# A change to a kernel

A Trainium2 kernel in raw Bass. Each change is traced through the code before it is run; then its result is given, and at the end why.

## The inputs

From the reference program:

~~~python
D_MODEL = 1024
BATCH = 1
SEQ = 256
DEPTH = 2
GRID_W = 64
CTX_LEN = 256
BRANCH_WIDTH = D_MODEL // 2
N_BRANCH = 3
HEAD_DIM = 64
NA_HEADS = BRANCH_WIDTH // HEAD_DIM
NA_KH_MAX = 8
NA_KW = 16
ROPE_THETA = 10000.0
NEG_INF = -1e30
POOL_WINDOWS = (2, 4, 8, 16)
POOL_GROUPS = len(POOL_WINDOWS)
POOL_GROUP_DIM = BRANCH_WIDTH // POOL_GROUPS
HY_ORDER = 2
HY_SHORT = 3
HY_EMB_DIM = 33
HY_FILTER_HIDDEN = 64
HY_MIN_DECAY = math.log(1e-2) / 0.3
HY_MAX_DECAY = math.log(1e-2) / 1.5
N_EXPERTS = 16
N_GROUPS = 4
EXPERTS_PER_GROUP = N_EXPERTS // N_GROUPS
TOP_K = 2
EXPERT_FF = D_MODEL // 2
N_MOD = 6
RMS_EPS = 1e-6
POOL_OFF = 3 * BRANCH_WIDTH
HY_OFF = POOL_OFF + BRANCH_WIDTH
GATE_OFF = HY_OFF + (HY_ORDER + 1) * BRANCH_WIDTH
IN_WIDTH = GATE_OFF + N_BRANCH * D_MODEL
kernel_name = 'hybrid_natten_pool_hyena_moe_dit'
~~~

## The kernel

This version passes the check below. Parts that the changes do not touch are left out, as marked.

~~~python
from contextlib import ExitStack
import concourse.bass as bass
from concourse import mybir
P = 128
D = 1024
DK = D // P
SEQ = 256
CTX = 256
NT = SEQ + CTX
DEPTH = 2
BW = D // 2
BK = BW // P
HEADS = 8
DH = 64
GRID = 64
KW = 16
E_N = 16
FF = 512
# ... lines 19 to 24 left out
HY_O = 2
# ... lines 26 to 37 stand in the diff
OUT_C = 4
# ... lines 39 to 44 stand in the diff
C_SB = C_TAP + NTAP * 12
C_SKIP = C_SB + 12
C_FILT = C_SKIP + HY_O * BK
C_N = C_FILT + 3
# ... lines 49 to 53 left out
def build(nc, a, out):
    ctx = ExitStack()
    with ctx:
        def sb(name, shape, dt=F32):
            return ctx.enter_context(nc.sbuf_tensor(name, shape, dt))
        def sem(name):
            return ctx.enter_context(nc.semaphore(name))
        def sems(name, n=DEPTH):
            return [sem(f"{name}{i}") for i in range(n)]
        def both(name):
            return [sem(name)] * DEPTH
        def tcols(l):
            return NT if l == 0 else SEQ
        def streams(l):
            return 2 if l == 0 else 1
        h_rows = [nc.dram_tensor(f"h_rows{l}", [NT, D], F32).ap() for l in range(DEPTH)]
        y_rows = [nc.dram_tensor(f"y_rows{l}", [E_N * tcols(l), D], F32).ap() for l in range(DEPTH)]
# ... lines 71 to 83 stand in the diff
        csil = sb("csil", [P, DK, 32])
        slot0 = sb("slot0", [P, E_N])
        tok_id = sb("tok_id", [P, 4])
        par = [sb(f"par{l}", [P, C_N]) for l in range(DEPTH)]
# ... lines 88 to 100 stand in the diff
            return mix[:, o:o + n]
        ys = area(0, 6144).rearrange("p (n c t) -> p n c t", n=3, c=BK)
# ... lines 103 to 105 left out
        kT = area(6144, 2048).rearrange("p (c t) -> p c t", c=BK)
        vtok = area(8192, 2048).rearrange("p (j f) -> p j f", j=4)
# ... lines 108 to 114 stand in the diff
        fw1 = area(3328, 64)[0:HY_E, :]
        fw2 = area(3392, 64)[0:HY_H, :]
        fhid = area(3456, 3 * 256).rearrange("p (i t) -> p i t", i=3)
        fpm = area(4352, 2048).rearrange("p (i j c) -> p i j c", i=2, j=2)
        fraw = area(6400, 2048).rearrange("p (i j c) -> p i j c", i=2, j=2)
# ... lines 120 to 127 stand in the diff
        ypool = work[:, 2048:4096].rearrange("p (c t) -> p c t", c=BK)
        zt = work[:, 0:1024].rearrange("p (j c) -> p j c", j=2)
        hy_y = work[:, 1024:3072].rearrange("p (f c) -> p f c", f=4)
        hy_t = work[:, 3072:4096].rearrange("p (i c) -> p i c", i=2)
# ... lines 132 to 137 stand in the diff
        pT_s = area(10240, 3072).rearrange("p (i k t) -> p i k t", i=2, k=6)
# ... lines 139 to 148 left out
        hg = area(8192, 2048).rearrange("p (i d) -> p i d", i=2)
        heT = area(10240, 2048).rearrange("p (i k t) -> p i k t", i=2, k=DK)
        hid = area(12288, 1024).rearrange("p (i f) -> p i f", i=2)
# ... lines 152 to 158 stand in the diff
        bank = [ctx.enter_context(nc.psum_tensor(f"bank{i}", [P, 512], F32)) for i in range(8)]
        s_ld = sem("constants_loaded")
# ... lines 161 to 166 stand in the diff
        s_cs = sem("c_silu")
        f_p = both("filter_pe")
        f_d = both("filter_dve")
# ... lines 170 to 174 left out
        n_sq = sem("norm_squares")
        n_mm = sem("norm_sums")
        n_a = sem("norm_mean")
        n_s = sem("norm_root")
        n_x = sem("norm_scaled")
        n_h = sem("norm_modulated")
        j_pe = sems("proj_products")
        j_c = sems("conv_centre")
        j_d = sems("proj_taken_dve")
        j_a = sems("proj_taken_act")
# ... lines 185 to 188 left out
        y_f = sems("spectrum_ready")
# ... lines 190 to 195 stand in the diff
        b_fix = sems("bias_masked")
# ... lines 197 to 204 left out
        g_pe = sems("merge_products")
        g_t = sems("gate_tanh")
        g_d = sems("merge_taken")
# ... lines 208 to 251 left out
        e_c = sem("final_copied")
        e_s = sem("output_stored")
# ... lines 254 to 257 left out
        def chunk_src(l, i):
# ... lines 259 to 268 left out
            i -= MERGE_C
# ... lines 270 to 284 stand in the diff
                if l:
                    sp.wait_ge(z_x[l - 1], 16)
                sp.dma_start(w3s, a["hy_w3"][l]).then_inc(s_ldl[l], 16)
                sp.dma_start(decay, a["decay"]).then_inc(s_ldl[l], 16)
                sp.dma_start(fz, a["filter_in"]).then_inc(s_ldl[l], 16)
                sp.dma_start(fw1, a["hy_w1"][l]).then_inc(s_ldl[l], 16)
# ... lines 291 to 323 stand in the diff
                        put(at + 2 + h, h, wu, s, h, 4)
                    for h in range(2):
                        put(at + 4 + h, 2 + h, wd, s - 1, h, 2)
                with sp.Fori(0, 7) as i:
                    step(2 * i + 1)
# ... lines 329 to 335 stand in the diff
                with sp.If(most > P):
                    with sp.Fori(0, tcols(l) // P - 1) as r:
                        with sp.Fori(0, E_N) as e:
                            b = r * E_N + e
                            gu = [a[n][l].rearrange("e (k p) n -> p e k n", p=P) for n in ("w_gate_e", "w_up_e")]
                            dn = a["w_down_e"][l].rearrange("e (k p) n -> p e k n", p=P)
# ... lines 342 to 352 stand in the diff
            sp.wait_ge(e_c, 4)
            sp.dma_start(out[0, P:2 * P, :], htok[:, 1, :]).then_inc(e_s, 16)
            sp.wait_ge(e_s, 32)
        @block.gpsimd
        def _(pool):
# ... lines 358 to 369 stand in the diff
                pool.dma_start(slot_tok[l].rearrange("(p x) o -> p (x o)", p=P), zero_ids).then_inc(q_zd[l], 16)
# ... lines 371 to 411 left out
                with pool.If(most > P):
                    with pool.Fori(0, (nt - 1) * E_N) as b:
# ... lines 414 to 418 left out
                        pool.dma_start(y_rows[l][bass.ds(b * P + E_N * P, P), :], yb[:, 0, :]).then_inc(v_s[l], 16)
# ... lines 420 to 425 left out
        def _(pe):
            mm = nc.tensor.matmul
            tp = nc.tensor.transpose
            def norm_pe(inst, cols):
                for k in range(DK):
# ... lines 431 to 441 stand in the diff
                        last = mm(bank[5 + g % 2][:, 2 * c:2 * c + 2], mrow[:, g % 2, c * P:(c + 1) * P], sel2[:],
                                  start=True, stop=True)
                    last.then_inc(m_co[l], 1)
                def mod(g):
                    if g >= 2:
                        pe.wait_ge(m_tk[l], 12 * l + g - 1)
                    for h in range(2):
                        slot = (2 * g + h) % RS
                        pe.wait_ge(ring_full[slot], full_at(base + 2 * g + h))
# ... lines 451 to 453 left out
                        last.then_inc(ring_used, 1)
# ... lines 455 to 476 left out
                mm(bank[0][0:HY_H, 0:SEQ], fw1, fz, start=True, stop=True).then_inc(f_p[l], 1)
# ... lines 478 to 481 left out
                mm(bank[1][0:HY_H, 0:SEQ], fw2, fhid[0:HY_H, 1, :], start=True, stop=True).then_inc(f_p[l], 1)
# ... lines 483 to 492 left out
                for g in range(6, 12):
# ... lines 494 to 530 stand in the diff
                       ).then_inc(pw_pe[l], 1)
                pe.wait_ge(j_a[l], 16)
                pe.wait_ge(pw_a[l], 4 * l + BK)
                n = 0
                for o in range(HY_O):
                    for s in range(S):
# ... lines 537 to 546 left out
                        if n:
                            pe.wait_ge(y_m[l], 2 * n)
# ... lines 549 to 622 left out
                with pe.Fori(0, 3) as n:
# ... lines 624 to 663 stand in the diff
                for j in range(nt):
                    for k in range(DK):
                        last = mm(bank[6][:, j * E_N:(j + 1) * E_N], hT[:, k, j * P:(j + 1) * P], wrt[:, k, :],
# ... lines 667 to 687 left out
                xb = base + PRE_C
                pe.wait_ge(t_ev[l], 2 * nt)
                def rows_t(par_, e, owed):
                    for i in range(2):
                        for k in range(4):
                            last = tp(bank[i][:, k * P:(k + 1) * P], hg[:, par_, (4 * i + k) * P:(4 * i + k + 1) * P],
                                      ident)
                            if owed and i + k == 0:
                                last.then_inc(ring_used, 1)
                    last.then_inc(x_tr[l], 1)
                def gate_up(par_, s, idx, slots):
                    pe.wait_ge(x_ha[l], 16 * l + s + 1)
                    pe.wait_ge(x_hd[l], 16 * l + s + 1)
# ... lines 701 to 709 stand in the diff
                    pe.wait_ge(x_hid[l], 16 * l + s + 1)
                    for k in range(FK):
                        last = tp(bank[4][:, k * P:(k + 1) * P], hid[:, par_, k * P:(k + 1) * P], ident)
                        if owed and k == 0:
                            last.then_inc(ring_used, 1)
                    last.then_inc(x_ht[l], 1)
# ... lines 716 to 726 stand in the diff
                        last.then_inc(x_y[l] if h else ring_used, 1)
                def fulls(off):
                    return [full_at(xb + off + i) for i in range(6)]
                for e in range(2):
# ... lines 731 to 735 left out
                    if e == 0:
# ... lines 737 to 743 stand in the diff
                    if more:
                        pe.wait_ge(x_g[l][1 - par_], 16 * ((s + 1) // 2 + 1) if isinstance(s, int) else
# ... lines 746 to 758 left out
                pe.nop().then_inc(ring_used, 1)
                pe.wait_ge(q_ix[l], l + 1)
                most = pe.value_load(cnt_u[0:1, 0:1], min_val=0, max_val=NT)
                with pe.If(most > P):
                    pe.nop().then_inc(v_done[l], 1)
                    with pe.Fori(0, (nt - 1) * E_N) as b:
# ... lines 765 to 770 left out
                        pe.wait_ge(v_d[l], b * 6 + 2)
# ... lines 772 to 778 stand in the diff
                        for k in range(FK):
# ... lines 780 to 782 left out
                        pe.wait_ge(v_wd[l], b * 16 + 16)
# ... lines 784 to 790 stand in the diff
                        pe.nop().then_inc(v_done[l], 1)
# ... lines 792 to 802 left out
            pe.wait_ge(n_h, 5 * DK)
# ... lines 804 to 809 left out
        def _(act):
            A = nc.scalar.activation
            def norm_act(inst, cols, nstream):
                if inst:
                    l = (inst - 1) // 2
                    act.wait_ge(o_d[l] if inst % 2 else z_x[l], 8 * nstream if inst % 2 else 16)
                for k in range(DK):
                    if k >= 2:
                        act.wait_ge(n_mm, inst * DK + k - 1)
                    A(sqb[:, k % 2, 0:cols], xT[:, k, 0:cols], ACT.Square).then_inc(n_sq, 1)
                act.wait_ge(n_a, inst + 1)
                A(nrm[:, 1, 0:cols], nrm[:, 0, 0:cols], ACT.Sqrt).then_inc(n_s, 1)
                for k in range(DK):
                    act.wait_ge(n_x, inst * DK + k + 1)
                    if inst == 4:
                        A(hT[:, k, 0:cols], hT[:, k, 0:cols], ACT.Identity, scale=fin_g[:, k:k + 1]).then_inc(n_h, 1)
                        continue
                    w = inst % 2
                    for s in range(nstream):
                        v = hT[:, k, s * SEQ:(s + 1) * SEQ]
# ... lines 830 to 836 stand in the diff
                S = streams(l)
# ... lines 838 to 861 stand in the diff
                        A(qT[:, g - 16, 0:T], b[:, 0:T], ACT.Copy, scale=DH ** -0.5).then_inc(j_a[l], 1)
                    elif g < 24:
                        A(kT[:, g - 20, :], b[:, :], ACT.Copy).then_inc(j_a[l], 1)
                    else:
                        h, j = divmod(g - 24, 4)
                        A(vtok[:, j, h * 256:(h + 1) * 256], b[:, 0:256], ACT.Copy).then_inc(j_a[l], 1)
# ... lines 868 to 871 left out
                for n in range(2 * S):
                    if n:
                        act.wait_ge(y_f[l], 4 * n)
                    for j in range(2):
                        act.wait_ge(y_tp[l], 2 * n + j + 1)
                        A(zt[:, j, :], bank[4 + j][:, :], ACT.Copy).then_inc(y_zt[l], 1)
# ... lines 878 to 887 left out
                def evac(h):
# ... lines 889 to 901 left out
                    A(qT[p0:p0 + DH, c, 0:T], bank[7][p0:p0 + DH, 0:T], ACT.Copy).then_inc(a_o[l], 1)
                act.wait_ge(y_z[l], 2 * S * BK)
                exps(0)
                for h in range(HEADS):
                    evac(h)
# ... lines 907 to 917 stand in the diff
                A(rt[:, 1, 0:nt * E_N], bank[6][:, 0:nt * E_N], ACT.Exp, scale=-1.0).then_inc(q_ex[l], 1)
# ... lines 919 to 927 left out
                def tanh(par_, s):
                    act.wait_ge(x_gu[l], 16 * l + s + 1)
                    A(thb[:, par_, :], bank[2][:, :], ACT.Tanh, scale=0.5).then_inc(x_th[l], 1)
# ... lines 931 to 970 left out
            for j in range(2):
                for i in range(2):
                    act.wait_ge(e_t, 2 * j + i + 1)
                    A(htok[:, j, i * 512:(i + 1) * 512], bank[2 * j + i][:, :], ACT.Copy).then_inc(e_c, 1)
        @block.vector
        def _(dve):
# ... lines 977 to 982 left out
            def norm_dve(inst, cols):
                dve.wait_ge(n_mm, (inst + 1) * DK)
                V.tensor_scalar(nrm[:, 0, 0:cols], bank[7][:, 0:cols], 1.0 / D, EPS, ALU.mult, ALU.add).then_inc(n_a, 1)
                dve.wait_ge(n_s, inst + 1)
                link(V.reciprocal(nrm[:, 2, 0:cols], nrm[:, 1, 0:cols]))
                link(V.tensor_tensor(nrm[:, 3, 0:cols], nrm[:, 2, 0:cols], nrm[:, 2, 0:cols], ALU.mult))
                link(V.scalar_tensor_tensor(nrm[:, 3, 0:cols], nrm[:, 0, 0:cols], -0.5, nrm[:, 3, 0:cols],
# ... lines 990 to 997 stand in the diff
# ... lines 998 to 1000 left out
            for l in range(DEPTH):
                T = tcols(l)
# ... lines 1003 to 1066 left out
                for g in range(12):
                    dve.wait_ge(j_c[l], g + 1)
                    dst = hv[:, g, 0:T] if g < 4 else hx[:, (g - 4) // 4, g % 4, 0:T]
                    dst = dst.rearrange("p (s t) -> p s t", t=SEQ)
                    src = bank[g % 4][:, 0:T].rearrange("p (s t) -> p s t", t=SEQ)
# ... lines 1072 to 1078 left out
                for c in range(BK):
# ... lines 1080 to 1084 left out
                    src, dst = ps_a, ps_b
                    for i in range(c):
# ... lines 1087 to 1090 left out
                        src, dst = dst, src
# ... lines 1092 to 1102 left out
                for o in range(HY_O):
                    for s in range(S):
                        if n:
                            dve.wait_ge(y_i[l], BK * n)
                        for h in range(2):
# ... lines 1108 to 1120 left out
                            last.then_inc(y_m[l], 1)
                            dve.wait_ge(y_m[l], 2 * n + h + 1)
                        for c in range(BK):
# ... lines 1124 to 1128 left out
                            V.tensor_tensor(z, hy_t[:, 0, 0:SEQ], hx[:, o, c, s * SEQ:(s + 1) * SEQ], ALU.mult
# ... lines 1130 to 1135 stand in the diff
                        dve.wait_ge(r_pe[l], 8 * l + u + 1)
                        link(V.tensor_tensor(rtmp[:, 0, :], bank[6 + u % 2][:, 0:SEQ], rope[:, 1, :], ALU.mult))
                        link(V.tensor_tensor(rtmp[:, 1, :], src[:, c, 0:SEQ], rope[:, 0, :], ALU.mult))
                        V.tensor_tensor(dst[:, c, :], rtmp[:, 0, :], rtmp[:, 1, :], ALU.add).then_inc(r_d[l], 1)
                        dve.wait_ge(r_d[l], 8 * l + u + 1)
                units = units_of[l]
                U = len(units)
# ... lines 1143 to 1149 stand in the diff
                        dve.wait_ge(a_sc[l], h * U + i + 1)
# ... lines 1151 to 1173 left out
                V.memset(merged, 0.0).then_inc(g_d[l], 2)
                dve.wait_ge(g_d[l], 2)
                with dve.Fori(0, 3) as n:
                    for m in range(DK):
                        dve.wait_ge(g_t[l], n * DK + (m + 1))
                        dve.wait_ge(g_pe[l], n * (2 * DK) + (2 * m + 2))
                        dve.wait_ge(g_d[l], n * DK + (m + 2))
                        V.scalar_tensor_tensor(mtmp[:, 0:T], gate_t[:, m % 2, 0:T], 1.0, bank[2 + m % 2][:, 0:T],
                                               ALU.add, ALU.mult).then_inc(dve_c, 1)
                        dve.wait_ge(dve_c, n * DK + (chain[0] + m + 1))
# ... lines 1184 to 1189 stand in the diff
                        v = xT[:, m, s * SEQ:(s + 1) * SEQ]
# ... lines 1191 to 1323 left out
def shape_constants():
# ... lines 1325 to 1355 left out
    idx = np.arange(P) % 32
# ... lines 1357 to 1360 left out
    c["colmask"] = np.tile(np.where(ok, 0.0, -1e30), (2, 1))
    edge = np.ones((BK, 16))
# ... lines 1363 to 1380 left out
def kernel(x, c, ctx, c_ctx, norm1_g, norm2_g, w_mod, b_mod, w_in, rpb, pool_w, pool_scale,
# ... lines 1382 to 1386 left out
    def cols(v):
# ... lines 1388 to 1403 left out
    r, q, slot, k = np.ix_(range(2), range(GRID), range(6), range(GRID))
# ... lines 1405 to 1422 left out
~~~

## The check

Each version is built for the chip and then run in the instruction-level simulator with its race detector on. The run must end, and the outputs must be finite and agree with the reference within bounds. A version can fail by a data race, a semaphore race, a deadlock, NaN or inf, wrong values, a read of memory that it has not written, or a refusal by the build. The simulator fills memory that was never written with NaN and refuses most reads of bytes that still belong to an earlier tile.

## Change 1, to the kernel above

~~~diff
--- before.py
+++ after.py
@@ -26,12 +26,15 @@
 EPS = 1e-6
 RPB_W = 2 * KW - 1
 F32 = mybir.dt.float32
+F32R = mybir.dt.float32r
 U32 = mybir.dt.uint32
 ALU = mybir.AluOpType
 ACT = mybir.ActivationFunctionType
 AX = mybir.AxisListType
-RS = 6
+RS = 3
 RW = 2048
+WS = 4
+AHEAD = 2
 MOD_C = 24
 IN_C = 14
 MERGE_C = 18
@@ -39,6 +42,8 @@
 PRE_C = MOD_C + IN_C + MERGE_C + OUT_C
 EXP_C = 6 * E_N
 LAYER_C = PRE_C + EXP_C
+HALVES = 2 * (IN_C + 2 * MERGE_C // 3 + OUT_C)
+DIRECT_C = LAYER_C - HALVES // 2
 C_G1, C_G2, C_BMOD = 0, 8, 16
 C_PS = C_BMOD + MOD_T
 C_TAP = C_PS + BK
@@ -71,13 +76,14 @@
         slot_tok = [nc.dram_tensor(f"slot_tok{l}", [E_N * NT, 1], F32).ap() for l in range(DEPTH)]
         ring = sb("ring", [P, RS, RW])
         xT = sb("xT", [P, DK, NT])
-        hT = sb("hT", [P, DK, NT])
+        h_hi = sb("h_hi", [P, DK, NT], F32R)
+        h_lo = sb("h_lo", [P, DK, NT], F32R)
+        w_hi = sb("w_hi", [P, WS, DK, P], F32R)
+        w_lo = sb("w_lo", [P, WS, DK, P], F32R)
         dft_f = sb("dft_f", [P, 2, 512])
         dft_i = sb("dft_i", [P, 4, SEQ])
         square = sb("square", [P, 4, P])
         ident, perm, tri, ones = (square[:, i, :] for i in range(4))
-        rope = sb("rope", [P, 2, SEQ])
-        colmask = sb("colmask", [P, GRID])
         edge = sb("edge", [P, BK, 16])
         nyq = sb("nyq", [P, 2])
         sel2 = sb("sel2", [P, 2])
@@ -88,13 +94,12 @@
         fin_g = sb("fin_g", [P, DK])
         cc = sb("cc", [P, 3, DK * 2])
         poolw = sb("poolw", [P, BK, P])
-        wrt = sb("wrt", [P, DK, E_N])
         rbias = sb("rbias", [P, E_N])
         mods = sb("mods", [P, MOD_T, 2])
         gs = sb("gs", [P, 2, DK, 2])
         half_gate = sb("half_gate", [P, DK, 2])
         small = sb("small", [P, 16])
-        MIX = 26624
+        MIX = 22528
         mix = sb("mix", [P, MIX])
         def area(o, n):
             assert o + n <= MIX
@@ -108,7 +113,8 @@
         hx = area(10240, 4096).rearrange("p (o c t) -> p o c t", o=2, c=BK)
         spec = area(14336, 4096).rearrange("p (o f c) -> p o f c", o=2, f=4)
         work = area(18432, 4096)
-        merged = area(22528, 4096).rearrange("p (k t) -> p k t", k=DK)
+        merged = area(6144, 4096).rearrange("p (k t) -> p k t", k=DK)
+        hT = area(10240, 4096).rearrange("p (k t) -> p k t", k=DK)
         w3s = area(0, 2048)[0:HY_H, :]
         decay = area(2048, 1024).rearrange("p (j c) -> p j c", j=2)
         fz = area(3072, 256)[0:HY_E, :]
@@ -120,8 +126,8 @@
         fabs_ = area(8448, 1024).rearrange("p (j c) -> p j c", j=2)
         fnorm = area(9472, 512)
         mrow = area(10240, 1024).rearrange("p (i c) -> p i c", i=2)
-        sqb = area(22528, 1024).rearrange("p (i t) -> p i t", i=2)
-        nrm = area(22528 + 1024, 2048).rearrange("p (i t) -> p i t", i=4)
+        sqb = area(18432, 1024).rearrange("p (i t) -> p i t", i=2)
+        nrm = area(18432 + 1024, 2048).rearrange("p (i t) -> p i t", i=4)
         up = work[:, 0:2 * POOL_L].rearrange("p (s t) -> p s t", s=2)
         ps_a = work[:, 576:576 + 2 * POOL_L].rearrange("p (s t) -> p s t", s=2)
         ps_b = work[:, 1152:1152 + 2 * POOL_L].rearrange("p (s t) -> p s t", s=2)
@@ -132,6 +138,9 @@
         qrot = area(14336, 1024).rearrange("p (c t) -> p c t", c=BK)
         krot = area(15360, 1024).rearrange("p (c t) -> p c t", c=BK)
         rtmp = area(16384, 512).rearrange("p (i t) -> p i t", i=2)
+        rope = area(16896, 512).rearrange("p (i t) -> p i t", i=2)
+        colmask = area(17408, GRID)
+        wrt = area(17472, DK * E_N).rearrange("p (k e) -> p k e", k=DK)
         prob = work[:, 0:2048].rearrange("p (u t) -> p u t", u=4)
         bias = work[:, 2048:2048 + 768].rearrange("p (i s j) -> p i s j", i=2, s=6)
         pstat = work[:, 2816:2816 + 32].rearrange("p (u i) -> p u i", u=4)
@@ -152,7 +161,7 @@
         thb = area(13312, 1024).rearrange("p (i f) -> p i f", i=2)
         hidT = area(14336, 1024).rearrange("p (i k t) -> p i k t", i=2, k=FK)
         yb = area(15360, 2048).rearrange("p (i d) -> p i d", i=2)
-        over_w = area(17408, 8192).rearrange("p (i x) -> p i x", i=2)
+        over_w = [area(0, 4096), area(17408, 4096)]
         over_idx = sb("over_idx", [P, 1], U32)
         fa = area(0, 4096).rearrange("p (j d) -> p j d", j=4)
         fb = area(8192, 4096).rearrange("p (j d) -> p j d", j=4)
@@ -161,6 +170,11 @@
         s_ldl = sems("layer_params_loaded")
         ring_full = [sem(f"ring_full{i}") for i in range(RS)]
         ring_used = sem("ring_used")
+        w_h = sem("weight_half_leading")
+        w_l = sem("weight_half_split")
+        w_u = sem("weight_half_used")
+        h_h = sem("operand_leading")
+        h_l = sem("operand_split")
         dve_c = sem("dve_chain")
         act_c = sem("act_chain")
         s_ce = sem("c_exp")
@@ -190,6 +204,7 @@
         y_m = sems("spectra_multiplied")
         y_i = sems("inverse_ready")
         y_z = sems("z_updated")
+        r_ld = both("rope_tables_loaded")
         r_pe = both("rope_swapped")
         r_d = both("rope_ready")
         b_ld = [sems(f"bias_loaded{l}_", 2) for l in range(DEPTH)]
@@ -270,15 +285,22 @@
             return a["w_out"][l].rearrange("(k p) n -> p k n", p=P)[:, :, i * 256:(i + 1) * 256], 8
         def rview(slot, k):
             return ring[:, slot, :].rearrange("p (k n) -> p k n", k=k)
+        def merge_chunk(m):
+            n, r = divmod(m, DK)
+            return 6 * n + 3 * (r // 4) + 2 * (r % 4 // 2)
+        split_c = [MOD_C <= i < PRE_C and not (MOD_C + IN_C <= i < PRE_C - OUT_C and (i - MOD_C - IN_C) % 3 == 1)
+                   for i in range(LAYER_C)]
+        halves_to = [2 * sum(split_c[:i + 1]) for i in range(LAYER_C)]
+        direct_to = [i + 1 - sum(split_c[:i + 1]) for i in range(LAYER_C)]
         def full_at(idx):
             return 16 * (idx // RS + 1)
         block = ctx.enter_context(nc.Block())
         @block.sync
         def _(sp):
             for dst, name in ((cc[:, 0, :], "c_cols"), (dft_f[:], "dft_f"), (square[:], "square"), (xT[:], "x_cols"),
-                              (dft_i[:], "dft_i"), (rope[:], "rope"), (colmask[:], "colmask"), (edge[:], "edge"),
+                              (dft_i[:], "dft_i"), (edge[:], "edge"),
                               (nyq[:], "nyq"), (sel2[:], "sel2"), (slot0[:], "slot0"), (tok_id[:], "tok_id"), (par[0][:], "par0"),
-                              (par[1][:], "par1"), (fin_g[:], "fin_g"), (wrt[:], "w_router"), (rbias[:], "router_bias")):
+                              (par[1][:], "par1"), (fin_g[:], "fin_g"), (rbias[:], "router_bias")):
                 sp.dma_start(dst, a[name]).then_inc(s_ld, 16)
             for l in range(DEPTH):
                 base = l * LAYER_C
@@ -291,33 +313,41 @@
                 sp.dma_start(fw2, a["hy_w2"][l]).then_inc(s_ldl[l], 16)
                 sp.dma_start(poolw[:], a["pool_w"][l].rearrange("g c d -> c g d")).then_inc(s_ldl[l], 16)
                 wm = a["w_mod"][l].rearrange("(h k p) (g n) -> p h k g n", p=P, h=2, n=512)
-                if l == 0:
-                    for j in range(RS):
-                        sp.dma_start(rview(j, 4), wm[:, j % 2, :, j // 2, :]).then_inc(ring_full[j], 16)
-                with sp.Fori(1 if l == 0 else 0, MOD_C // RS) as i:
-                    for j in range(RS):
-                        sp.wait_ge(ring_used, i * RS + (base + j + 1 - RS))
-                        sp.dma_start(rview(j, 4), wm[:, j % 2, :, bass.ds(i * (RS // 2) + j // 2, 1), :]
-                                     ).then_inc(ring_full[j], 16)
+                def slot_free(c):
+                    if c >= RS and split_c[c - RS]:
+                        sp.wait_ge(w_l, l * HALVES + halves_to[c - RS])
+                    elif l or c >= RS:
+                        sp.wait_ge(ring_used, l * DIRECT_C + (direct_to[c - RS] if c >= RS else c + 1 - RS))
+                for j in range(2 * RS):
+                    slot_free(j)
+                    sp.dma_start(rview(j % RS, 4), wm[:, j % 2, :, j // 2, :]).then_inc(ring_full[j % RS], 16)
+                with sp.Fori(1, MOD_C // (2 * RS)) as i:
+                    for j in range(2 * RS):
+                        sp.wait_ge(ring_used, i * (2 * RS) + (l * DIRECT_C + j + 1 - RS))
+                        sp.dma_start(rview(j % RS, 4), wm[:, j % 2, :, bass.ds(i * RS + j // 2, 1), :]
+                                     ).then_inc(ring_full[j % RS], 16)
                 for i in range(PRE_C - MOD_C):
                     src, k = chunk_src(l, i)
                     idx = base + MOD_C + i
-                    sp.wait_ge(ring_used, idx - RS + 1)
+                    slot_free(MOD_C + i)
                     sp.dma_start(rview(idx % RS, k), src).then_inc(ring_full[idx % RS], 16)
                 wg = a["w_gate_e"][l].rearrange("e (h k p) n -> p e h k n", p=P, h=2)
                 wu = a["w_up_e"][l].rearrange("e (h k p) n -> p e h k n", p=P, h=2)
                 wd = a["w_down_e"][l].rearrange("e (h k p) n -> p e h k n", p=P, h=2)
-                def put(idx, slot, w, e, h, k):
-                    sp.wait_ge(ring_used, idx - RS + 1)
-                    sp.dma_start(rview(slot, k), w[:, bass.ds(e, 1), h].rearrange("p e k n -> p (e k) n")
-                                 ).then_inc(ring_full[slot], 16)
-                xb = base + PRE_C
+                xd = l * DIRECT_C + direct_to[PRE_C - 1]
+                def put(c, slot, w, e, h, k):
+                    if isinstance(c, int) and c < RS:
+                        slot_free(PRE_C + c)
+                    else:
+                        sp.wait_ge(ring_used, c + (xd - RS + 1))
+                    sp.dma_start(rview(slot % RS, k), w[:, bass.ds(e, 1), h].rearrange("p e k n -> p (e k) n")
+                                 ).then_inc(ring_full[slot % RS], 16)
                 for h in range(2):
-                    put(xb + h, h, wg, 0, h, 4)
+                    put(h, h, wg, 0, h, 4)
                 for h in range(2):
-                    put(xb + 2 + h, 2 + h, wu, 0, h, 4)
+                    put(2 + h, 2 + h, wu, 0, h, 4)
                 def step(s):
-                    at = s * 6 + (xb - 2)
+                    at = s * 6 - 2
                     for h in range(2):
                         put(at + h, 4 + h, wg, s, h, 4)
                     for h in range(2):
@@ -329,7 +359,7 @@
                     step(2 * i + 2)
                 step(15)
                 for h in range(2):
-                    put(xb + 94 + h, 4 + h, wd, E_N - 1, h, 2)
+                    put(EXP_C - 2 + h, 4 + h, wd, E_N - 1, h, 2)
                 sp.wait_ge(q_ix[l], l + 1)
                 most = sp.value_load(cnt_u[0:1, 0:1], min_val=0, max_val=NT)
                 sp.wait_ge(x_hd[l], 16 * l + 1)
@@ -342,11 +372,11 @@
                             sp.wait_ge(x_y[l], 16 * l + 16)
                             sp.wait_ge(v_done[l], b + 1)
                             for i in range(2):
-                                sp.dma_start(over_w[:, i, :].rearrange("p (k n) -> p k n", k=8),
+                                sp.dma_start(over_w[i].rearrange("p (k n) -> p k n", k=8),
                                              gu[i][:, bass.ds(e, 1)].rearrange("p e k n -> p (e k) n")
                                              ).then_inc(v_w[l], 16)
                             sp.wait_ge(v_pe[l], b * 4 + 2)
-                            sp.dma_start(over_w[:, 0, :].rearrange("p (k n) -> p k n", k=4),
+                            sp.dma_start(over_w[0].rearrange("p (k n) -> p k n", k=4),
                                          dn[:, bass.ds(e, 1)].rearrange("p e k n -> p (e k) n")).then_inc(v_wd[l], 16)
             sp.wait_ge(e_c, 2)
             sp.dma_start(out[0, 0:P, :], htok[:, 0, :]).then_inc(e_s, 16)
@@ -358,12 +388,29 @@
             for l in range(DEPTH):
                 T = tcols(l)
                 nt = T // P
+                def trail(q, slot, x, raw):
+                    pool.wait_ge(w_h, q + 1)
+                    pool.tensor_tensor(w_lo[:, slot], rview(raw, 8)[:, :, x * P:(x + 1) * P],
+                                       w_hi[:, slot].bitcast(F32), ALU.subtract).then_inc(w_l, 1)
+                q0 = l * HALVES
+                for q in range(2 * IN_C + AHEAD):
+                    trail(q0 + q, q % WS, q % 2, (MOD_C + q // 2) % RS)
+                pool.wait_ge(y_m[l], 4 * streams(l))
+                pool.dma_start(rope, a["rope"]).then_inc(r_ld[l], 16)
+                pool.dma_start(colmask, a["colmask"]).then_inc(r_ld[l], 16)
+                pool.dma_start(wrt, a["w_router"]).then_inc(r_ld[l], 16)
                 for h in range(HEADS):
                     if h >= 2:
                         pool.wait_ge(a_mx[l], len(units_of[l]) * (h - 1))
                     else:
                         pool.wait_ge(y_z[l], 2 * streams(l) * BK)
                     pool.dma_start(bias[:, h % 2], a["rpb_win"][l, h]).then_inc(b_ld[l][h % 2], 16)
+                m0 = 2 * IN_C
+                with pool.Fori(0, 3) as n:
+                    for m in range(AHEAD, DK + AHEAD):
+                        trail(n * DK + (q0 + m0 + m), m % WS, m % 2, (MOD_C + IN_C + merge_chunk(m)) % RS)
+                for m in range(AHEAD, DK):
+                    trail(q0 + m0 + 3 * DK + m, m % WS, m % 2, (MOD_C + IN_C + MERGE_C + m // 2) % RS)
                 pool.wait_ge(o_d[l], 8 * streams(l))
                 pool.memset(zero_ids, 0.0).then_inc(q_z[l], 1)
                 pool.wait_ge(q_z[l], l + 1)
@@ -431,11 +478,20 @@
                     pe.wait_ge(n_sq, inst * DK + k + 1)
                     mm(bank[7][:, 0:cols], ones, sqb[:, k % 2, 0:cols], start=k == 0, stop=k == DK - 1
                        ).then_inc(n_mm, 1)
-            pe.wait_ge(s_ld, 16 * 17)
+            def mm3(dst, stat, mov, start, stop):
+                first = mm(dst, stat[0], mov[0], start=start, stop=False)
+                mm(dst, stat[1], mov[0], start=False, stop=False)
+                return first, mm(dst, stat[0], mov[1], start=False, stop=stop)
+            pe.wait_ge(s_ld, 16 * 14)
             for l in range(DEPTH):
                 T = tcols(l)
                 S = streams(l)
                 base = l * LAYER_C
+                q0 = l * HALVES
+                def w_part(slot, k):
+                    return w_hi[:, slot, k, :], w_lo[:, slot, k, :]
+                def h_part(k, c0, c1):
+                    return h_hi[:, k, c0:c1], h_lo[:, k, c0:c1]
                 def mod_columns(g):
                     pe.wait_ge(m_ev[l], 12 * l + g + 1)
                     for c in range(4):
@@ -494,37 +550,36 @@
                     mod(g)
                 mod_columns(11)
                 norm_pe(2 * l, NT)
-                pe.wait_ge(n_h, (2 * l + 1) * DK)
                 g = 0
-                for i in range(IN_C):
-                    idx = base + MOD_C + i
-                    slot = idx % RS
-                    pe.wait_ge(ring_full[slot], full_at(idx))
-                    w = rview(slot, 8)
-                    if i < 12:
-                        cols = NT if i >= 10 else T
-                        for x in range(2):
-                            if g >= 4:
-                                pe.wait_ge(j_d[l] if g - 4 < 16 else j_a[l], g - 3 if g - 4 < 16 else g - 19)
-                            for k in range(DK):
-                                last = mm(bank[g % 4][:, 0:cols], w[:, k, x * P:(x + 1) * P], hT[:, k, 0:cols],
-                                          start=k == 0, stop=k == DK - 1)
-                                if i and x + k == 0:
-                                    last.then_inc(ring_used, 1)
-                            last.then_inc(j_pe[l], 1)
-                            g += 1
-                    else:
-                        for j in range(4):
-                            pe.wait_ge(j_a[l], g - 19)
-                            for k in range(DK):
-                                last = mm(bank[g % 4][:, 0:256], hT[:, k, j * P:(j + 1) * P], w[:, k, :],
-                                          start=k == 0, stop=k == DK - 1)
-                                if j + k == 0:
-                                    last.then_inc(ring_used, 1)
-                            last.then_inc(j_pe[l], 1)
-                            g += 1
+                for i in range(12):
+                    cols = NT if i >= 10 else T
+                    for x in range(2):
+                        pe.wait_ge(w_l, q0 + g + 1)
+                        if g >= 4:
+                            pe.wait_ge(j_d[l] if g - 4 < 16 else j_a[l], g - 3 if g - 4 < 16 else g - 19)
+                        for k in range(DK):
+                            if g == 0:
+                                pe.wait_ge(h_l, 2 * DK * l + k + 1)
+                            first, last = mm3(bank[g % 4][:, 0:cols], w_part(g % WS, k), h_part(k, 0, cols),
+                                              k == 0, k == DK - 1)
+                            if g and k == 0:
+                                first.then_inc(w_u, 1)
+                        last.then_inc(j_pe[l], 1)
+                        g += 1
+                for i in range(2):
+                    pe.wait_ge(w_l, q0 + 24 + 2 * i + 2)
+                    for j in range(4):
+                        pe.wait_ge(j_a[l], g - 19)
+                        for k in range(DK):
+                            w = [v[:, 2 * i:2 * i + 2, k, :] for v in (w_hi, w_lo)]
+                            first, last = mm3(bank[g % 4][:, 0:256].rearrange("p (x n) -> p x n", x=2),
+                                              h_part(k, j * P, (j + 1) * P), w, k == 0, k == DK - 1)
+                            if j + k == 0:
+                                first.then_inc(w_u, 2 if i else 1)
+                        last.then_inc(j_pe[l], 1)
+                        g += 1
                 pe.wait_ge(j_pe[l], g)
-                pe.nop().then_inc(ring_used, 1)
+                pe.nop().then_inc(w_u, 2)
                 pe.wait_ge(j_d[l], 16)
                 for c in range(BK):
                     mm(bank[4 + c][:, 0:T], poolw[:, c, :], ypool[:, c, 0:T], start=True, stop=True
@@ -624,40 +679,39 @@
                     for m in range(DK):
                         h, r = divmod(m, 4)
                         b_at = base + MOD_C + IN_C + 3 * h + 1
-                        g_at = b_at - 1 + 2 * (r // 2)
-                        bslot, gslot = b_at % RS, g_at % RS
+                        bslot = b_at % RS
+                        pe.wait_ge(w_l, n * DK + (q0 + 2 * IN_C + m + 1))
                         if r == 0:
-                            pe.wait_ge(ring_full[bslot], n * 16 + full_at(b_at))
-                        if r % 2 == 0:
-                            pe.wait_ge(ring_full[gslot], n * 16 + full_at(g_at))
+                            pe.wait_ge(ring_full[bslot], n * (16 * 6 // RS) + full_at(b_at))
                         pe.wait_ge(g_d[l], n * DK + (m + 1))
                         for k in range(DK):
-                            last = mm(bank[m % 2][:, 0:T], rview(gslot, 8)[:, k, (r % 2) * P:(r % 2 + 1) * P],
-                                      hT[:, k, 0:T], start=k == 0, stop=k == DK - 1)
-                            if k == 0 and m and r % 2 == 0:
-                                last.then_inc(ring_used, 1 if r else 2)
+                            first, last = mm3(bank[m % 2][:, 0:T], w_part(m % WS, k), h_part(k, 0, T),
+                                              k == 0, k == DK - 1)
+                            if k == 0 and r == 0 and m:
+                                first.then_inc(ring_used, 1)
                         last.then_inc(g_pe[l], 1)
                         for k in range(BK):
                             last = mm(bank[2 + m % 2][:, 0:T], rview(bslot, 4)[:, k, r * P:(r + 1) * P],
                                       ys[:, bass.ds(n, 1), k, 0:T], start=k == 0, stop=k == BK - 1)
+                            if k == 0:
+                                last.then_inc(w_u, 1)
                         last.then_inc(g_pe[l], 1)
                     pe.wait_ge(g_pe[l], n * (2 * DK) + (2 * DK))
-                    pe.nop().then_inc(ring_used, 2)
-                pe.wait_ge(g_d[l], 3 * DK + 2)
+                    pe.nop().then_inc(ring_used, 1)
                 for m in range(DK):
-                    idx = base + PRE_C - OUT_C + m // 2
-                    if m % 2 == 0:
-                        pe.wait_ge(ring_full[idx % RS], full_at(idx))
+                    pe.wait_ge(w_l, q0 + 2 * IN_C + 3 * DK + m + 1)
                     if m >= 2:
                         pe.wait_ge(o_d[l], S * (m - 1))
                     for k in range(DK):
-                        last = mm(bank[m % 2][:, 0:T], rview(idx % RS, 8)[:, k, (m % 2) * P:(m % 2 + 1) * P],
-                                  merged[:, k, 0:T], start=k == 0, stop=k == DK - 1)
-                        if k == 0 and m and m % 2 == 0:
-                            last.then_inc(ring_used, 1)
+                        if m == 0:
+                            pe.wait_ge(h_l, 2 * DK * l + DK + k + 1)
+                        first, last = mm3(bank[m % 2][:, 0:T], w_part(m % WS, k), h_part(k, 0, T),
+                                          k == 0, k == DK - 1)
+                        if k == 0 and m:
+                            first.then_inc(w_u, 1)
                     last.then_inc(o_pe[l], 1)
                 pe.wait_ge(o_pe[l], DK)
-                pe.nop().then_inc(ring_used, 1)
+                pe.nop().then_inc(w_u, 1)
                 norm_pe(2 * l + 1, T)
                 pe.wait_ge(n_h, (2 * l + 2) * DK)
                 nt = T // P
@@ -701,9 +755,9 @@
                     for w in range(2):
                         for h in range(2):
                             c = 2 * w + h
-                            pe.wait_ge(ring_full[slots[c]], idx[c])
+                            pe.wait_ge(ring_full[slots[c] % RS], idx[c])
                             for k in range(4):
-                                last = mm(bank[2 + w][:], heT[:, par_, 4 * h + k, :], rview(slots[c], 4)[:, k, :],
+                                last = mm(bank[2 + w][:], heT[:, par_, 4 * h + k, :], rview(slots[c] % RS, 4)[:, k, :],
                                           start=h + k == 0, stop=h == 1 and k == 3)
                             last.then_inc(ring_used if c < 3 else x_gu[l], 1)
                 def hidden_t(par_, s, owed):
@@ -716,11 +770,11 @@
                 def down(par_, s, idx, slots, owed):
                     pe.wait_ge(x_hte[l], 16 * l + s + 1)
                     for h in range(2):
-                        pe.wait_ge(ring_full[slots[h]], idx[h])
+                        pe.wait_ge(ring_full[slots[h] % RS], idx[h])
                         for k in range(2):
                             for x in range(2):
                                 last = mm(bank[5 + x][:], hidT[:, par_, 2 * h + k, :],
-                                          rview(slots[h], 2)[:, k, x * 512:(x + 1) * 512],
+                                          rview(slots[h] % RS, 2)[:, k, x * 512:(x + 1) * 512],
                                           start=h + k == 0, stop=h + k == 2)
                                 if owed and h + k + x == 0:
                                     last.then_inc(ring_used, 1)
@@ -737,7 +791,7 @@
                         gate_up(0, 0, fulls(0)[0:4], (0, 1, 2, 3))
                         pe.wait_ge(x_gu[l], 16 * l + 1)
                 def step(par_, s, i, off, more):
-                    f = [i * 32 + v for v in fulls(off)]
+                    f = [i * (16 * 12 // RS) + v for v in fulls(off)]
                     hidden_t(1 - par_, s - 1, False)
                     gate_up(par_, s, f[0:4], (4, 5, 0, 1))
                     down(1 - par_, s - 1, f[4:6], (2, 3), True)
@@ -772,7 +826,7 @@
                         pe.wait_ge(v_w[l], b * 32 + 32)
                         for i in range(2):
                             for k in range(DK):
-                                last = mm(bank[2 + i][:], heT[:, 0, k, :], over_w[:, i, k * FF:(k + 1) * FF],
+                                last = mm(bank[2 + i][:], heT[:, 0, k, :], over_w[i][:, k * FF:(k + 1) * FF],
                                           start=k == 0, stop=k == DK - 1)
                         last.then_inc(v_pe[l], 1)
                         pe.wait_ge(v_d[l], b * 6 + 4)
@@ -784,7 +838,7 @@
                         for i in range(2):
                             for k in range(FK):
                                 last = mm(bank[5 + i][:], hidT[:, 0, k, :],
-                                          over_w[:, 0, k * D + i * 512:k * D + (i + 1) * 512],
+                                          over_w[0][:, k * D + i * 512:k * D + (i + 1) * 512],
                                           start=k == 0, stop=k == FK - 1)
                         last.then_inc(v_pe[l], 1)
                         pe.wait_ge(v_pe[l], b * 4 + 4)
@@ -830,7 +884,10 @@
                         last = A(v, v, ACT.Identity, scale=gs[:, w, k, s:s + 1],
                                  bias=mods[:, 3 * w * DK + k, s:s + 1])
                     last.then_inc(n_h, 1)
-            act.wait_ge(s_ld, 16 * 17)
+                    if w == 0:
+                        act.wait_ge(n_h, inst * DK + k + 1)
+                        A(h_hi[:, k, :], hT[:, k, :], ACT.Copy).then_inc(h_h, 1)
+            act.wait_ge(s_ld, 16 * 14)
             A(cc[:, 1, :], cc[:, 0, :], ACT.Exp, scale=-1.0).then_inc(s_ce, 1)
             for l in range(DEPTH):
                 T = tcols(l)
@@ -838,24 +895,43 @@
                 base = l * LAYER_C
                 pc = par[l]
                 def mod_rows(g):
-                    act.wait_ge(ring_used, base + 2 * g + 2)
+                    act.wait_ge(ring_used, l * DIRECT_C + 2 * g + 2)
                     if g >= 2:
                         act.wait_ge(m_co[l], 12 * l + g - 1)
                     A(mrow[:, g % 2, :], bank[5 + g % 2][:, :], ACT.Copy).then_inc(m_ev[l], 1)
+                q0 = l * HALVES
+                def lead(q, slot, x, raw, full):
+                    act.wait_ge(ring_full[raw], full)
+                    if not isinstance(q, int) or q >= WS:
+                        act.wait_ge(w_u, q - (WS - 1))
+                    A(w_hi[:, slot], rview(raw, 8)[:, :, x * P:(x + 1) * P], ACT.Copy).then_inc(w_h, 1)
+                def lead_in(q):
+                    at = base + MOD_C + q // 2
+                    lead(q0 + q, q % WS, q % 2, at % RS, full_at(at))
                 for i in range(2):
                     act.wait_ge(f_d[l], 6 * l + 1 + i)
                     A(fhid[0:HY_H, 1 + i, :], fhid[0:HY_H, 0, :], ACT.Sin).then_inc(f_a[l], 1)
                     mod_rows(i)
                 for g in range(2, 12):
                     mod_rows(g)
+                for q in range(AHEAD):
+                    lead_in(q)
                 act.wait_ge(m_d[l], l + 1)
                 norm_act(2 * l, NT, 2)
                 for g in range(12):
+                    lead_in(g + AHEAD)
                     act.wait_ge(j_pe[l], g + 1)
                     dst = hv[:, g, 0:T] if g < 4 else hx[:, (g - 4) // 4, g % 4, 0:T]
                     A(dst, bank[g % 4][:, 0:T], ACT.Identity, scale=pc[:, C_TAP + 12 + g:C_TAP + 13 + g],
                       bias=pc[:, C_SB + g:C_SB + g + 1]).then_inc(j_c[l], 1)
+                for g in range(12, 16):
+                    lead_in(g + AHEAD)
                 for g in range(16, 32):
+                    if g < 24:
+                        lead_in(g + AHEAD)
+                    elif g % 4 == 0:
+                        for x in range(2):
+                            lead_in(26 + (g - 24) // 2 + x)
                     act.wait_ge(j_pe[l], g + 1)
                     b = bank[g % 4]
                     if g < 20:
@@ -907,11 +983,22 @@
                     if h + 1 < HEADS:
                         exps(h + 1)
                 act.wait_ge(a_tr[l], HEADS * (U // 2))
+                at0 = base + MOD_C + IN_C
                 with act.Fori(0, 3) as n:
                     for m in range(DK):
+                        q = m + AHEAD
+                        at = at0 + merge_chunk(q)
+                        lead(n * DK + (q0 + 2 * IN_C + q), q % WS, q % 2, at % RS, n * (16 * 6 // RS) + full_at(at))
                         act.wait_ge(g_pe[l], n * (2 * DK) + (2 * m + 1))
                         act.wait_ge(g_d[l], n * DK + (m + 1))
                         A(gate_t[:, m % 2, 0:T], bank[m % 2][:, 0:T], ACT.Tanh, scale=0.5).then_inc(g_t[l], 1)
+                act.wait_ge(g_pe[l], 3 * 2 * DK - 1)
+                for k in range(DK):
+                    act.wait_ge(g_d[l], 2 + 2 * DK + k + 1)
+                    A(h_hi[:, k, 0:T], merged[:, k, 0:T], ACT.Copy).then_inc(h_h, 1)
+                for m in range(AHEAD, DK):
+                    at = base + PRE_C - OUT_C + m // 2
+                    lead(q0 + 2 * IN_C + 3 * DK + m, m % WS, m % 2, at % RS, full_at(at))
                 norm_act(2 * l + 1, T, S)
                 nt = T // P
                 act.wait_ge(q_lg[l], l + 1)
@@ -990,8 +1077,17 @@
                                             ALU.mult, ALU.mult))
                 link(V.scalar_tensor_tensor(nrm[:, 1, 0:cols], nrm[:, 3, 0:cols], 1.5, nrm[:, 2, 0:cols],
                                             ALU.add, ALU.mult))
-                for k in range(DK):
-                    V.tensor_tensor(hT[:, k, 0:cols], xT[:, k, 0:cols], nrm[:, 1, 0:cols], ALU.mult).then_inc(n_x, 1)
+                lag = 2 if inst in (0, 2) else 0
+                for k in range(DK + lag):
+                    if k < DK:
+                        V.tensor_tensor(hT[:, k, 0:cols], xT[:, k, 0:cols], nrm[:, 1, 0:cols], ALU.mult
+                                        ).then_inc(n_x, 1)
+                    if lag and k >= lag:
+                        trail_h(k - lag, 8 * inst, hT, cols)
+            def trail_h(k, before, src, cols):
+                dve.wait_ge(h_h, before + k + 1)
+                V.tensor_tensor(h_lo[:, k, 0:cols], src[:, k, 0:cols], h_hi[:, k, 0:cols].bitcast(F32), ALU.subtract
+                                ).then_inc(h_l, 1)
             dve.wait_ge(s_ce, 1)
             link(V.tensor_scalar(cc[:, 2, :], cc[:, 1, :], 1.0, None, ALU.add))
             link(V.reciprocal(cc[:, 1, :], cc[:, 2, :]))
@@ -1130,6 +1226,7 @@
                                             ).then_inc(y_z[l], 1)
                             dve.wait_ge(y_z[l], BK * n + c + 1)
                         n += 1
+                dve.wait_ge(r_ld[l], 48 * (l + 1))
                 for i, (src, dst) in enumerate(((qT, qrot), (kT, krot))):
                     for c in range(BK):
                         u = i * BK + c
@@ -1143,7 +1240,7 @@
                 def maxes(h):
                     dve.wait_ge(b_ld[l][h % 2], 16 * (h // 2 + 1))
                     v = bias[:, h % 2]
-                    V.tensor_tensor(v, v, colmask[:].unsqueeze(1).to_broadcast([P, 6, GRID]), ALU.add
+                    V.tensor_tensor(v, v, colmask.unsqueeze(1).to_broadcast([P, 6, GRID]), ALU.add
                                     ).then_inc(b_fix[l], 1)
                     dve.wait_ge(b_fix[l], h + 1)
                     for i, (x, s) in enumerate(units):
@@ -1184,6 +1281,8 @@
                         V.tensor_tensor(merged[:, m, 0:T], merged[:, m, 0:T], mtmp[:, 0:T], ALU.add
                                         ).then_inc(g_d[l], 1)
                 chain[0] += 3 * DK
+                for k in range(DK):
+                    trail_h(k, 2 * DK * l + DK, merged, T)
                 for m in range(DK):
                     dve.wait_ge(o_pe[l], m + 1)
                     for s in range(S):
~~~

### Trace

1. The hunks in order.
   - Constants: `RS` 6→3, `WS = 4`, `AHEAD = 2`, `HALVES`, `DIRECT_C`.
   - Buffers: `ring` halved. New F32R `h_hi`, `h_lo`, `w_hi`, `w_lo`. `rope`, `colmask`, `wrt`, `hT`, `merged`, `sqb`, `nrm` move inside `mix`, and `MIX` shrinks. `over_w` becomes two areas.
   - Semaphores: `w_h`, `w_l`, `w_u`, `h_h`, `h_l`, `r_ld`.
   - Helpers: `merge_chunk`, `split_c`, `halves_to`, `direct_to`.
   - SP: three constant loads go, `slot_free` and `put` are recounted.
   - Pool: `trail`, table loads.
   - PE: `mm3` in projection, merge and output, and expert slots modulo `RS`.
   - ACT: `lead`, `h_hi` copies.
   - DVE: `trail_h`, a wait on `r_ld`.

2. Space in bytes per partition. `ring` 24576, `xT` 16384, `h_*` 32768 and `w_*` 32768 give 106496. `dft_f`, `dft_i`, `square` add 10240; `edge`, `nyq`, `sel2` 272; `csil` 1024; `slot0`, `tok_id` 80. `par` is 1016 if `C_N` is 127. `fin_g`, `cc`, `poolw` add 2272; `rbias`, `mods`, `gs`, `half_gate`, `small` 704; `mix` 90112; `over_idx` 4. The sum is 212220. The Trainium skill's SBUF page puts the usable part near 208 KiB, about 212,800, leaving about 600 bytes. Lines 139 to 148 may hold further small tensors, so the total cannot be closed.

3. Constant loads. The list now holds `c_cols`, `dft_f`, `square`, `x_cols`, `dft_i`, `edge`, `nyq`, `sel2`, `slot0`, `tok_id`, `par0`, `par1`, `fin_g`, `router_bias`: 14. It matches `16 * 14`. `rope`, `colmask`, `wrt` come from Pool after `y_m >= 4 * streams(l)`. DVE posts 2 per (o, s) and there are 2S of those, so all reads of `spec` (14336 to 18432) are over. DVE waits `r_ld` for 48(l+1), three loads of 16 each.

4. Counts: `LAYER_C` = 24+14+18+4+96 = 156, divisible by 3. `HALVES` = 2·(14+12+4) = 60, divisible by `WS`. `DIRECT_C` = 126. In the modulation part chunk 3 waits `ring_used >= 1`, and chunk 6 (i=1, j=0) waits 6+1-3 = 4. Both are right.

5. Norm split. ACT writes `h_hi[:, k, :]` after `n_h`; DVE `trail_h(k - 2, 8 * inst)` waits `h_h`. Layer 0 makes 8 + 8 increments, so instance 2 starts at 16 = 8·2. Does `hT` at 10240 clash with `hx`, which ACT writes from g=4? PE group 0 waits `h_l` up to 8, and ACT waits `j_pe` before each `hx` write, so all reads of `hT` are over. `mrow` shares 10240 too, but DVE's norm waits `n_mm`, issued by PE after `mod_columns(11)`, and the TensorE page says matmuls complete in program order.

6. Projection halves. Does ACT's `lead_in(g + 2)` block PE? At g=12 it waits `w_u >= 11`; PE posts the 11th at the start of group 11, whose half q=11 was led at g=9. At g=24 ACT leads 26 and 27, needing `w_u` 23 and 24; PE's group 24 start gives 24 and needs `w_l >= 26` and `j_a >= 5`, both reachable. At g=28 ACT leads 28 and 29, needing 25 and 26; PE posts +2 at the start of group 28, giving 26. The nop brings 28. No cycle here. The token chunks use slots 0,1 and then 2,3, as q = 24..27 modulo 4.

7. The pair `h_hi`/`w_lo` in `mm3`: hi·hi, lo·hi, hi·lo, only the first with the start flag. Operands are written as F32R by ACT, DVE and Pool, all in SBUF, so Pool touches no PSUM.

8. Merge chunks, layer 0. Chunks 38 gate, 39 branch, 40 gate, 41 gate, 42 branch, 43 gate. With `RS = 3` branch chunks 39 and 42 both sit in slot 0. What frees slot 0 for chunk 42? `slot_free(42)` looks at `split_c[39]`; (39-38)%3 == 1, so it is False, and SP waits `ring_used >= direct_to[39]`. `direct_to[39]` = 40 - (14 + 1) = 25.

9. Who supplies 25? Modulation releases 24 chunks: `last.then_inc(ring_used, 1)` per h, in agreement with ACT's `2 * g + 2` reaching 24 at g=11. Projection now posts only `w_u`. In the merge the increments are `if k == 0 and r == 0 and m: first.then_inc(ring_used, 1)`, first true at m=4, and the nop after m=7. So the 25th increment is on the first gate product of m=4.

10. PE at n=0, m=4: h=1, r=0, `b_at` = 24+14+3+1 = 42, `bslot` = 0. Before that first product stands `pe.wait_ge(ring_full[bslot], n * (16 * 6 // RS) + full_at(b_at))`, and `full_at(42)` = 16·(14+1) = 240. Slot 0 has received chunks 0, 3, ..., 39: 14 loads, 224. Reaching 240 needs chunk 42.

11. Could anything else break the tie? SP issues in order and stands at chunk 42's wait for `ring_used >= 25`, with the count at 24. PE stands at `ring_full[0] >= 240`, and its 25th increment is behind that wait. ACT and Pool post `w_h` and `w_l`, neither of which SP is waiting on. Chunk 41 did load (`w_l >= 30`), so gate half q=32 is available; only the branch wait ahead of the gate products blocks. With six slots chunk 42 depended on chunk 36, so the early wait was harmless. The cycle is closed on every schedule.

12. Other places. `V.memset(merged, 0.0)` now covers 6144 to 10240, where `kT` and `vtok` lie. Is DVE ordered after PE's last read of `vtok`? Lines 1151 to 1173 are left out, so this stays open. The `h_hi` rewrite waits `g_pe` 47, the last gate group, and closes. Output m=0 lost its `g_d` wait, but `h_l` from `trail_h` follows all of DVE's merge adds, which closes it.

13. Weighing: the space margin and the `merged` overlap are possible only. The SP/PE cycle at chunk 42 is certain in layer 0 with n=0, so the kernel is expected never to leave the merge: PE waits for chunk 42, and SP waits for PE to release chunk 39.

Verdict before the run: it deadlocks (chance of passing: 3 in 100).

### Result

The version deadlocked.

~~~text
DeadlockException: Deadlock detected!
simulate(): machine quiescent with 6 timeline(s) still parked — deadlock:
  Core 0: SP waits for PE, PE waits for SP.
  The program has branches, so an instruction said to be still to come may never run.
  Core 0: SP is stuck at I-179 (DMACopy, kernel.py:333): ring_used (Sem106) is 24 and must be >= 25. PE I-3156 (Matmult, kernel.py:482) would add 1, but comes 1 instruction after I-3154, where PE is stuck; 75 more instructions would add to it.
  Core 0: PE is stuck at I-3154 (RegisterAlu, just before kernel.py:482): ring_full0 (Sem103) is 224 and must be >= 240. SP I-179 (DMACopy, kernel.py:333) would add 16, but SP is stuck at it; 37 more instructions would add to it.
  Core 0: PL is stuck at I-815 (TensorTensor, kernel.py:393): weight_half_leading (Sem107) is 34 and must be >= 35. ACT I-6725 (Activation, kernel.py:907) adds 1 on each pass of its loop, and ACT is stuck in that loop at I-6775; 57 more instructions would add to it.
  Core 0: DVE is stuck at I-8584 (RegisterAlu, just before kernel.py:1278): gate_tanh0 (Sem178) is 4 and must be >= 5. ACT I-6734 (Activation, kernel.py:994) adds 1 on each pass of its loop, and ACT is stuck in that loop at I-6775; 7 more instructions would add to it.
  Core 0: ACT is stuck at I-6775 (RegisterAlu, just before kernel.py:907): ring_full1 (Sem104) is 224 and must be >= 240. SP I-181 (DMACopy, kernel.py:333) would add 16, but comes 1 instruction after I-179, where SP is stuck; 37 more instructions would add to it.
~~~

## Trying a fix

Steps 8 to 11 found this. SP's "ring_used is 24 and must be >= 25" is chunk 42, PE's "ring_full0 is 224 and must be >= 240" its early branch wait. The repair must release chunk 39 before that wait; moving it behind the gate products also covers chunks 48 and 54.

~~~diff
--- before.py
+++ after.py
@@ -682,6 +682,4 @@
                         bslot = b_at % RS
                         pe.wait_ge(w_l, n * DK + (q0 + 2 * IN_C + m + 1))
-                        if r == 0:
-                            pe.wait_ge(ring_full[bslot], n * (16 * 6 // RS) + full_at(b_at))
                         pe.wait_ge(g_d[l], n * DK + (m + 1))
                         for k in range(DK):
@@ -691,4 +689,6 @@
                                 first.then_inc(ring_used, 1)
                         last.then_inc(g_pe[l], 1)
+                        if r == 0:
+                            pe.wait_ge(ring_full[bslot], n * (16 * 6 // RS) + full_at(b_at))
                         for k in range(BK):
                             last = mm(bank[2 + m % 2][:, 0:T], rview(bslot, 4)[:, k, r * P:(r + 1) * P],
~~~

The gate products of m=4 need only w_l 33, from chunk 41, which has loaded, and g_d 5. Their first product gives ring_used 25, so SP loads 42 and then 43, and ACT goes on. The totals stay 126 and 60 per layer. The patch adds no count or space. What remains open is code that the first run never reached: the output split, the experts on three slots, layer 1, and the accuracy. Chance of passing: 77 in 100.

The patched version passed the check.

The run confirms the reordered wait and, with it, the output split, the experts on three slots and layer 1, as far as the simulator's check goes; the patched version was not run on a chip. The patch cures the fault and gives up nothing of the change: PE still waits before it first reads the branch chunk, and no wait was added. The other printed ring waits need no such move.

## Why change 1 failed

The rule is that an increment which frees a slot must not stand behind a wait for the load that needs the slot. It follows from the code's own waits. With `RS = 6` chunk 42 replaced chunk 36, already released in projection, so the early wait was harmless.

The patch moves only the wait; the release stays on the first gate product of m=4. It is safe there: it follows m=3's branch products, the last reads of chunk 39, and matmuls complete in program order by the Trainium skill's TensorE page. On a chip the failing version would hang too, since the skill's page on hangs names unsatisfiable semaphore waits as a usual cause.

The trace in hindsight. Steps 8 to 11 decided it, and they hold. Step 2 rested on left-out lines (139 to 148) and on a guessed `C_N`; its 212220 bytes follow from the printed shapes with that guess and with `MOD_T` taken as 48, which is not printed either. The build got past the space question. Step 12's doubt about `V.memset(merged, 0.0)` over `kT` and `vtok` also rested on left-out lines. The patched version keeps that overlap and the race detector accepted it, so the doubt is settled for the simulator.

To carry over. When a ring is made shallower, find for each load the increment that frees its slot, and check that the consumer's wait for that load does not stand ahead of the instruction carrying that increment.
